# A change to a kernel

A Trainium2 kernel in Tile. Each change is traced through the code before it is run; then its result is given, and at the end why.

## The inputs

From the reference program:

~~~python
D_MODEL = 1024
BATCH = 1
SEQ = 1024
DEPTH = 1
MLA_HEADS = 8
MLA_Q_LORA = 256
MLA_KV_LORA = 128
MLA_NOPE_DIM = 64
MLA_ROPE_DIM = 32
MLA_V_DIM = 64
ROPE_THETA = 10000.0
Q_BLOCK = 128
SC_DIM = 256
SC_WIDTH = 3
SSD_HEADS = 4
SSD_HEAD_DIM = 64
SSD_GROUPS = 2
SSD_STATE = 128
SSD_CONV_WIDTH = 4
SSD_CHUNK = 128
FFN_DIM = 2816
FFN_CONV_WIDTH = 3
NORM_EPS = 1e-6
MLA_QK_DIM = MLA_NOPE_DIM + MLA_ROPE_DIM
MLA_OUT = MLA_HEADS * MLA_V_DIM
SSD_DIM = SSD_HEADS * SSD_HEAD_DIM
SSD_CONV_DIM = SSD_DIM + 2 * SSD_GROUPS * SSD_STATE
SSD_IN = SSD_DIM + SSD_CONV_DIM + SSD_HEADS
IN_WIDTHS = (MLA_Q_LORA, MLA_KV_LORA, MLA_ROPE_DIM, SC_DIM, SC_DIM, SC_DIM, SSD_IN)
IN_SPLITS = tuple(int(v) for v in np.cumsum(IN_WIDTHS)[:-1])
D_IN = sum(IN_WIDTHS)
D_MIX = MLA_OUT + SC_DIM + SSD_DIM
N_HEADS_A = 4
HEAD_DIM_A = 64
W_A = N_HEADS_A * 2 * HEAD_DIM_A
N_HEADS_B = 4
HEAD_DIM_B = D_MODEL // 8
W_B = N_HEADS_B * HEAD_DIM_B
CONV_W = 4
MLSTM_CHUNK = 64
EPS = 1e-6
def setup_inputs(seed=0):
    out = dict(first_inputs(seed))
    for name, value in second_inputs(seed + 1).items():
        if name != "x":
            out[name + "_2"] = value
    return out
def setup_inputs(seed=0):
    import zlib
    import numpy as np
    out = dict(_drawn_inputs(seed))
    spreads = {}
    factors = {'norm_ffn_pre': 2.82,
     'norm_ffn_post': 11.037,
     'mla_q_norm': 8.0,
     'mla_kv_norm': 8.0,
     'ssd_conv_b': 7.781,
     'ssd_dt_bias': 22.368,
     'ssd_norm': 30.112,
     'norm_a_2': 111.666,
     'norm_b_2': 96.828,
     'ssd_a_log': 8.0,
     'ffn_conv_b': 4.972,
     'norm_post_2': 13.955}
    for name, (base, spread) in spreads.items():
        noise = np.random.default_rng([zlib.crc32(name.encode()), seed]).standard_normal(out[name].shape)
        drawn = base * np.exp(spread * noise) if base else spread * noise
        out[name] = __import__('jax').numpy.asarray(drawn.astype(out[name].dtype))
    for name, factor in factors.items():
        out[name] = (out[name] * factor).astype(out[name].dtype)
    return out
~~~

## The kernel

This version passes the check below. Parts that the changes do not touch are left out, as marked.

~~~python
# ... lines 1 to 6 stand in the diff
from concourse import mybir
from concourse.masks import make_identity
from concourse._compat import with_exitstack
F32 = mybir.dt.float32
F32R = mybir.dt.float32r
BF16 = mybir.dt.bfloat16
I32 = mybir.dt.int32
# ... lines 14 to 17 left out
P = 128
S = 1024
D = 1024
# ... lines 21 to 26 left out
def tile_two_blocks(ctx: ExitStack, tc: tile.TileContext, A: dict, out: bass.AP):
# ... lines 28 to 31 left out
    sm = ctx.enter_context(tc.tile_pool(name="small", bufs=6))
    wp = ctx.enter_context(tc.tile_pool(name="wts", bufs=6))
    ap = ctx.enter_context(tc.tile_pool(name="arena", bufs=33))
    dp = ctx.enter_context(tc.tile_pool(name="dram", bufs=1, space=bass.MemoryType.DRAM))
    uid = [0]
    def nm(s):
        uid[0] += 1
        return f"{s}_{uid[0]}"
    def act_tile(shape, s="t", dt=F32):
        return ap.tile(shape, dt, tag="a", name=nm(s))
    def ex_tile(shape, s="ex"):
        return ap.tile(shape, F32, tag="ex", name=nm(s), bufs=4)
    def pt_tile(shape, s="pT", dt=F32):
        return ap.tile(shape, dt, tag="pT", name=nm(s), bufs=5)
    def ss_tile(shape, s="ss"):
        return ap.tile(shape, F32, tag="ssw", name=nm(s), bufs=2)
    def small(n, s="s"):
        return sm.tile([P, n], F32, tag=f"s{n}", name=nm(s))
    def mm(o, l, r, start, stop, onto=False):
        nc.tensor.matmul(o, l, r, start=start, stop=stop, skip_group_check=onto)
    def pipeline(n, stages):
        for i in range(n + max(l for l, _ in stages)):
            for lag, f in stages:
                if 0 <= i - lag < n:
                    f(i - lag)
# ... lines 57 to 74 left out
    def rstd_of(ss, n, inv, s="r"):
        r = small(n, s)
        nc.gpsimd.tensor_scalar(out=r, in0=ss, scalar1=inv, scalar2=EPS, op0=ALU.mult, op1=ALU.add)
        nc.gpsimd.tensor_tensor(out=r, in0=r, in1=nhalf.to_broadcast([P, n]), op=ALU.pow)
        return r
    def bcast(src_row, n, dst, eng=None):
        (eng or nc.gpsimd).dma_start(out=dst, in_=src_row.partition_broadcast(P) if len(src_row.shape) == 1 else src_row.to_broadcast([P, n]))
    def gain_tile(name, mk=None, eng=None):
        g = (mk or act_tile)([P, D], "g")
        bcast(A[name], D, g, eng)
        return g
    def hl_tile(shape, s="w", dt=F32R):
        return wp.tile(shape, dt, tag="hl", name=nm(s))
    def raw_tile(shape, s="raw", dt=F32):
        return wp.tile(shape, dt, tag="raw", name=nm(s), bufs=2)
    def split(raw, hi, lo, eng=nc.vector):
        nc.scalar.copy(hi, raw)
        eng.tensor_tensor(out=lo, in0=raw, in1=hi.bitcast(F32), op=ALU.subtract)
    last_load = [None]
    def wunit(srcs, kt, n, arena=False, mk_raw=None, eng=nc.vector):
        mk = act_tile if arena else hl_tile
        raw = (mk_raw or raw_tile)([P, kt, n])
        o = 0
        for s in srcs:
            w = s.shape[1]
            last_load[0] = nc.sync.dma_start(out=raw[:, :, o:o + w], in_=s.rearrange("(k p) n -> p k n", p=P))
            o += w
        hi, lo = mk([P, kt, n], "whi", F32R), mk([P, kt, n], "wlo", F32R)
        split(raw, hi, lo, eng)
        return hi, lo
    class HT:
        def __init__(self):
            self.t = {}
        def put(self, hf, j):
            if (hf, j) not in self.t:
                self.t[hf, j] = (act_tile([P, 2, 512], "hh", F32R), act_tile([P, 2, 512], "hl", F32R))
            return self.t[hf, j]
        def hi(self, hf, k):
            return self.t[hf, k // 2][0][:, k % 2, :]
        def lo(self, hf, k):
            return self.t[hf, k // 2][1][:, k % 2, :]
    def norm_stages(get, gain, H, mk=None, on_pool=0):
# ... lines 117 to 123 stand in the diff
        def n2(t):
            xt, xn, r = st[t]
            if 2 < t < on_pool:
                nc.scalar.mul(xn, xt, r)
                nc.gpsimd.tensor_tensor(out=xn, in0=xn, in1=gain, op=ALU.mult)
            else:
                nc.vector.scalar_tensor_tensor(out=xn, in0=xt, scalar=r, in1=gain, op0=ALU.mult, op1=ALU.mult)
        def n3(t):
            hf, o = t // 4, (t % 4) * P
            xn = st.pop(t)[1]
            if callable(H):
                return H(t, xn)
            for q in range(2):
                pt = p_tr([P, 4, P])
                for k in range(4):
                    nc.tensor.transpose(out=pt[:, k, :], in_=xn[:, (4 * q + k) * P:(4 * q + k + 1) * P], identity=ident)
                for j in range(2):
                    hi, lo = H.put(hf, 2 * q + j)
                    nc.scalar.copy(hi[:, :, o:o + P], pt[:, 2 * j:2 * j + 2, :])
                    nc.vector.tensor_tensor(out=lo[:, :, o:o + P], in0=pt[:, 2 * j:2 * j + 2, :],
                                            in1=hi[:, :, o:o + P].bitcast(F32), op=ALU.subtract)
        return n1, n2, n3
    tr_tag = ["tp", 2]
    def p_tr(shape=None):
        return ps.tile(shape or [P, 512], F32, tag=tr_tag[0], name=nm("tp"), bufs=tr_tag[1])
    hooks = []
    def halfway():
        if hooks:
            hooks.pop()()
# ... lines 153 to 162 left out
    def tm_mm(o, units, H, t, some=range(8)):
        hf, c = t // 4, (t % 4) * P
        ks = []
        for hi, lo in units:
            for k in range(hi.shape[1]):
# ... lines 168 to 174 left out
    class Pairs:
# ... lines 176 to 178 left out
        def __init__(self, w, cols, B, place, start=((3, 7), (1, 2), (6, 4, 5))):
            self.w, self.cols, self.B, self.place = w, cols, B, place
            self.raw, self.lhs, self.u = {}, {}, {}
            self.made = self.done = self.ready = 0
            self.seq = [(p, n) for ns in start for p in range(2) for n in ns]
            self.seq += [(p, n) for p in range(2, len(cols)) for n in (3, 7, 1, 2, 6, 4, 5)]
            self.hold = len(self.seq)
        def load(self, p):
            self.raw[p] = {}
            for q, c0 in zip((1, 3), self.cols[p]):
                r = act_tile([P, 8, P], "raw")
                nc.sync.dma_start(out=r, in_=self.w[:, c0:c0 + P].rearrange("(k p) n -> p k n", p=P))
                self.raw[p][q], self.raw[p][q + 1] = r[:, 0:4, :], r[:, 4:8, :]
        def sums(self, p, eng):
            r = self.raw[p]
            for n, x, y, op in (("S1", 3, 4, ALU.add), ("S2", "S1", 1, ALU.subtract), ("S4", 2, "S2", ALU.subtract), ("S3", 1, 3, ALU.subtract)):
                r[n] = self.place(p, n) or pt_tile([P, 4, P], n)
# ... lines 196 to 200 left out
        def operand(self, p, n):
            if n in (3, 7, 6, 5) and "S1" not in self.raw[p]:
                self.sums(p, nc.vector)
            x = self.raw[p][{1: 1, 2: 2, 4: 4, 5: "S1", 6: "S2", 7: "S3", 3: "S4"}[n]]
            w = self.lhs[p, n] = hl_tile([P, 2, 4, P], "w")
            nc.scalar.copy(w[:, 0], x)
            nc.vector.tensor_tensor(out=w[:, 1], in0=x, in1=w[:, 0].bitcast(F32), op=ALU.subtract)
            if 0 < p < len(self.cols) - 1:
# ... lines 209 to 218 left out
        def u_tile(self, n="u"):
            self.made += 1
            return (ss_tile if self.made % 3 == 0 else ex_tile)([P, S], n)
        def pieces(self, pt):
# ... lines 223 to 225 left out
            w = self.lhs.pop((p, n))
# ... lines 227 to 232 left out
                    yield
            u = self.u
            m = {2: 3, 3: 3, 7: 7}.get(n)
            if m and (p, m) not in u:
                u[p, m] = self.u_tile()
            if n == 1:
# ... lines 239 to 244 stand in the diff
                nc.scalar.copy(f(1, 0), pt)
            elif n == 2:
# ... lines 247 to 258 stand in the diff
        def step(self, pt):
            for _ in self.pieces(pt):
                pass
            return self.seq[self.done - 1]
        def result(self, p, which):
            return self.u.pop((p, (3, 7)[which]))
        def run(self, ps, done, also={}):
            due = []
            while self.done < len(self.seq):
                p, n = self.step(ps.tile([P, 512], F32, tag="m", name=nm("m")))
                if due:
                    due.pop(0)()
# ... lines 271 to 276 left out
    def tm_weights(w, cols, kc, arena=False):
        units = []
        n = sum(c1 - c0 for c0, c1 in cols)
        k = 0
        while k < 8:
            kk = min(kc, 8 - k)
            units.append(wunit([w[k * P:(k + kk) * P, c0:c1] for c0, c1 in cols], kk, n, arena))
            k += kk
        return units
    sc_bufs = [4]
    def p_sc():
        return ps.tile([P, 512], F32, tag="sc", name=nm("sc"), bufs=sc_bufs[0])
    def soft_scores(st, key, products, n, scale, least=P):
        pts, mx = [], small(2, "mx")
        for b in range(0, n, 512):
            w = min(512, n - b)
            c = max(w, least)
            pt = p_sc()
# ... lines 295 to 301 left out
        nb = small(1, "nb")
# ... lines 303 to 305 left out
    def soft_exp(st, key, ex, scale):
        pts, nb = st[key]
        sums = small(2, "sum")
        for i, (pt, b, w) in enumerate(pts):
            nc.scalar.activation(out=ex[:, b:b + w], in_=pt[:, 0:w], func=AF.Exp, scale=scale, bias=nb, accum_out=sums[:, i:i + 1])
        st[key] = (ex, sums, len(pts))
    def soft_rs(st, key):
# ... lines 313 to 315 left out
        rs = small(1, "rs")
        nc.vector.reciprocal(out=rs, in_=sums[:, 0:1])
        return ex, rs
    c1 = ExitStack()
    cp1 = c1.enter_context(tc.tile_pool(name="const1", bufs=1))
    wd = A["ffn_w_down"][0]
    KH = 11
    TX, TY = [[dp.tile([P, D], F32, name=f"{n}{k}") for k in range(KH)] for n in ("tx", "ty")]
    def down_sums():
        st = {}
        lo, hi = slice(0, 512), slice(512, 1024)
        tt = lambda o, x, y, op: nc.gpsimd.tensor_tensor(out=o, in0=x, in1=y, op=op)
        def load(k):
            st[k] = x, y = ex_tile([P, D], "wx"), ex_tile([P, D], "wy")
            with tc.issue_after(last_load[0].ins):
                nc.sync.dma_start(out=x, in_=wd[k * P:(k + 1) * P, :])
                nc.sync.dma_start(out=y, in_=wd[(KH + k) * P:(KH + k + 1) * P, :])
        def sums(k):
            x, y = st[k]
            tt(y[:, hi], y[:, hi], x[:, hi], ALU.subtract)
            tt(x[:, hi], x[:, hi], x[:, lo], ALU.subtract)
            tt(x[:, lo], y[:, hi], x[:, lo], ALU.add)
            tt(y[:, lo], y[:, lo], x[:, lo], ALU.subtract)
        def store(k):
            for dst, t_ in zip((TX[k], TY[k]), st.pop(k)):
                nc.sync.dma_start(out=dst, in_=t_)
        for i in range(KH + 2):
            for lag, f in ((2, store), (0, load), (1, sums)):
                if 0 <= i - lag < KH:
                    f(i - lag)
            yield
    feat = cp.tile([P, 14 * 8 + 4 * 44], F32, name="feat")
    with tc.tile_pool(name="psA", bufs=3, space=PSUM) as ps:
# ... lines 349 to 363 left out
        H1 = HT()
        xts = {}
        def load_x(t):
            xts[t] = ex_tile([P, D], "x")
            nc.sync.dma_start(out=xts[t], in_=x_in[t * P:(t + 1) * P, :])
        def tmp_tile(shape, s="tmp", dt=F32):
            return hl_tile(shape, s, dt) if s != 'g' else raw_tile(shape)
# ... lines 371 to 373 left out
        g_pre = tmp_tile([P, D], "g")
        bcast(A["norm_mix_pre"], D, g_pre, nc.sync)
        raws = []
        for k in range(4):
            raws.append(act_tile([P, 2, 420], "rawA"))
# ... lines 379 to 383 left out
        bcA = act_tile([P, 1024], "bcA")
# ... lines 385 to 387 left out
        bcast(A["ssd_dt_bias"], 4, bcA[:, 640:644], nc.sync)
        bcast(A["ssd_a_log"], 4, bcA[:, 644:648], nc.sync)
        bcast(A["ssd_d"], 4, bcA[:, 648:652], nc.sync)
        cqT = [(act_tile([P, 2, 512], "cqh", F32R), act_tile([P, 2, 512], "cql", F32R)) for _ in range(2)]
        ckT = (act_tile([P, S], "ckh", F32R), act_tile([P, S], "ckl", F32R))
        dtr = cp1.tile([P, 8, 4], F32, name="dtr")
# ... lines 394 to 400 stand in the diff
        sa = {}
        def a_mm(t):
            pt = ps.tile([P, 1024], F32, tag="p2", name=nm("pA"))
            tm_mm(pt[:, :420], uA, H1, t)
            sa[t] = [pt]
        def a_sq(t):
            pt = sa[t][0]
            cn = pt_tile([P, 384], "cn")
            ss = small(2)
            nc.scalar.activation(out=cn[:, 0:256], in_=pt[:, 0:256], func=AF.Square, accum_out=ss[:, 0:1])
            nc.scalar.activation(out=cn[:, 256:384], in_=pt[:, 256:384], func=AF.Square, accum_out=ss[:, 1:2])
            nc.vector.tensor_scalar(out=ss[:, 1:2], in0=ss[:, 1:2], scalar1=2.0, scalar2=None, op0=ALU.mult)
            r = rstd_of(ss, 2, 1.0 / 256)
            sa[t] += [cn, r]
        def a_nm(t):
# ... lines 416 to 420 left out
            tmp = small(32, "krt")
# ... lines 422 to 428 left out
        def a_tr(t):
            hf, o = t // 4, (t % 4) * P
            pt, cn, r, kr = sa.pop(t)
# ... lines 432 to 444 left out
        def rotary():
# ... lines 446 to 467 left out
            nc.scalar.activation(out=tt, in_=ang, func=AF.Abs)
            nc.vector.tensor_scalar(out=tt, in0=tt, scalar1=-1.0, scalar2=math.pi / 2, op0=ALU.mult, op1=ALU.add)
            nc.scalar.activation(out=c_tm, in_=tt, func=AF.Sin)
        def rotary_q():
            cst = ss_tile([P, 8, P], "cst")
# ... lines 473 to 508 left out
        def split_uA(ks):
            for k in ks:
                uA.append((act_tile([P, 2, 420], "uAh", F32R), act_tile([P, 2, 420], "uAl", F32R)))
                nc.scalar.copy(uA[k][0], raws[k])
                (nc.gpsimd if k % 2 else nc.vector).tensor_tensor(out=uA[k][1], in0=raws[k], in1=uA[k][0].bitcast(F32), op=ALU.subtract)
        zs = [act_tile([P, 4, 256], "zs") for _ in range(2)]
        def z_mm(t):
            pt = ps.tile([P, 1024], F32, tag="p2", name=nm("pz"))
            tm_mm(pt[:, :256], uz, H1, t)
# ... lines 518 to 520 left out
        def ahead(t):
            if t + 4 < NT:
                load_x(t + 4)
            if t == 1:
                uz.extend(tm_weights(w_in, [(1184, 1440)], 4))
# ... lines 526 to 531 left out
        n1(0)
        n2(0)
        split_uA(range(2))
        n3(0)
        split_uA(range(2, 4))
        rotary()
        n1 = skip0(n1)
        n2 = skip0(n2)
        n3 = skip0(n3)
        uz, rot = [], []
        pipeline(NT, [(3, a_nm), (0, n1), (1, n2), (1, n3), (2, a_mm), (1, ahead), (2, a_sq), (3, a_tr), (3, z_mm)])
        mix = {}
        def mix_alloc(j):
            mix[j] = [act_tile([P, 2, 512], "mix") for _ in range(2)]
# ... lines 546 to 550 left out
        def fm_unit(w, c0, H):
            u = ahead_w.pop(c0)
# ... lines 553 to 561 left out
        def p_ss():
            return ps.tile([P, 512], F32, tag=ss_tag[0], name=nm("ss"), bufs=ss_tag[1])
        g = {}
        for n_ in ("dt", "adt", "dfs", "dte", "dec", "tm"):
            g[n_] = cp1.tile([P, 8, 4], F32, name=f"ssd_{n_}")
# ... lines 567 to 601 left out
        def s_a(i):
            c, gi = ssteps[i]
            cs = slice(c * P, (c + 1) * P)
            xsT, BT = xbc[gi], xbc[2 + gi]
            w1 = ss_tile([P, 8, P], "ssw")
            Bt, xdt, xdte, xsD = [w1[:, k, :] for k in range(4)]
            w2 = ss_tile([P, 8, P], "ssw")
            sd[i] = (w1, w2)
            for e in range(2):
                h = 2 * gi + e
                nc.vector.tensor_scalar(out=w2[:, e, :], in0=triU, scalar1=g["adt"][:, c, h:h + 1], scalar2=None, op0=ALU.mult)
# ... lines 613 to 623 left out
        def s_b(i):
# ... lines 625 to 627 left out
            w1, w2 = sd[i]
# ... lines 629 to 635 left out
        def s_c(i):
            w1, w2 = sd[i]
            nc.gpsimd.tensor_tensor(out=w2[:, 4:6, :], in0=w2[:, 2:4, :], in1=w1[:, 4, :].unsqueeze(1).to_broadcast([P, 2, P]), op=ALU.mult)
        def s_d(i):
# ... lines 640 to 642 left out
            w1, w2 = sd[i]
# ... lines 644 to 668 left out
        def s_e(c):
            y = zs[c // 4][:, c % 4, :]
            junk = pt_tile([P, 256], "junk")
            ss = small(1)
# ... lines 673 to 685 left out
        NQ = 8
# ... lines 687 to 693 left out
        def load_kv():
            raw = ex_tile([P, 8, 2, 64], "rawkv")
# ... lines 696 to 703 left out
        def load_q(g):
            raw = raw_tile([P, 2, 4, P])
# ... lines 706 to 792 left out
        for q in range(ns):
            fast = q < NQ
            t0 = 2 * q if fast else 2 * NQ + 4 * (q - NQ)
# ... lines 796 to 808 left out
        cols = [1440 + m * P for m in (0, 2, 4, 1, 3, 5)] + [c0 + i * P for i in range(2) for c0 in (672, 928, 416)]
# ... lines 810 to 812 left out
        for n_, m in enumerate((0, 2, 4)):
# ... lines 814 to 820 left out
        for n_, f in enumerate(dense):
# ... lines 822 to 830 left out
            if n_ in (7, 8):
                load_q(n_ - 7)
                k_tiles(n_ - 7, 0)
    with ExitStack() as ph:
# ... lines 835 to 840 left out
        at = {}
# ... lines 842 to 846 left out
        def a_exp(i, e):
            soft_exp(at, (i, e), ex_tile([P, S]), MLA_SCALE)
# ... lines 849 to 853 left out
        def a_tp(i, e):
            pr, qt = asteps[i]
            ex = at.pop((i, e))[0]
            tl = []
            for b in range(0, qt + 1, 4):
# ... lines 859 to 862 left out
                pT = pt_tile([P, 4, P])
# ... lines 864 to 875 left out
        def a_out(i):
            pr, qt = asteps[i]
            o = (qt % 4) * P
            nc.scalar.copy(mix[pr // 2][qt // 4][:, pr % 2, o:o + P], at.pop(i)[:, 0:P])
        na = len(asteps)
        ss_tag[:] = ["ss", 1]
# ... lines 882 to 914 left out
    x1d = dp.tile([S, D], F32, name="x1d")
    x2d = dp.tile([S, D], F32, name="x2d")
    with ExitStack() as ph:
# ... lines 918 to 920 left out
        def load_out(wname, k0, eng=lambda k: nc.vector):
            return [wunit([A[wname][0][k * P:(k + 1) * P, :]], 1, 1024, arena=k >= k0, mk_raw=act_tile, eng=eng(k)) for k in range(8)]
        def out_proj(mixed, uo, gain, src, dst, extra, order, late=()):
            st = {}
            def o_split(t):
                c = slice((t % 4) * P, (t % 4 + 1) * P)
                sh = [pt_tile([P, 4, P], "sh", F32R) for _ in range(2)]
                sl = act_tile([P, 8, P], "sl", F32R)
# ... lines 929 to 934 left out
            def o_mm(t):
                sh, sl = st[t]
                last = dst is out2 and t == order[-1]
                c2 = [slice(n * 512, (n + 1) * 512) for n in range(2)]
                pt = [p2()] * 2 if not last else [p2() for _ in range(2)]
# ... lines 940 to 945 left out
                st[t] = (c2, pt, last)
            def o_post(t):
                c2, pt, last = st[t]
                xt = ex_tile([P, D], "xr")
                nc.gpsimd.dma_start(out=xt, in_=src[t * P:(t + 1) * P, :])
                o = [ex_tile([P, D], "xo")] * 2 if not last else [ex_tile([P, D], "xo") for _ in range(2)]
                s2 = small(2)
                ss = [small(1) for _ in range(2)] if last else [s2[:, n:n + 1] for n in range(2)]
                for n, c in enumerate(c2):
                    nc.scalar.activation(out=o[n][:, c], in_=pt[n][:, c], func=AF.Square, accum_out=ss[n])
                    nc.vector.tensor_tensor(out=o[n][:, c], in0=pt[n][:, c], in1=gain[:, c], op=ALU.mult)
                nc.gpsimd.tensor_tensor(out=ss[0], in0=ss[0], in1=ss[1], op=ALU.add)
                r = rstd_of(ss[0], 1, 1.0 / D)
                for n, c in enumerate(c2):
                    nc.vector.scalar_tensor_tensor(out=o[n][:, c], in0=o[n][:, c], scalar=r, in1=xt[:, c], op0=ALU.mult, op1=ALU.add)
                    if last:
                        (nc.sync, nc.scalar)[n].dma_start(out=dst[t * P:(t + 1) * P, c], in_=o[n][:, c])
                if not last:
                    nc.gpsimd.dma_start(out=dst[t * P:(t + 1) * P, :], in_=o[0])
                st[t] = o
            pipeline(NT, [(lag, lambda i, f=f: f(order[i])) for lag, f in extra(lambda t: st.pop(t)[0]) + [(0, o_split), (1, o_mm), (1, o_post)] + late])
        uo = load_out("w_out", 3, lambda k: (nc.gpsimd, nc.vector)[k % 2])
        g_post = gain_tile("norm_mix_post", ss_tile)
        g_ffn = gain_tile("norm_ffn_pre", ss_tile)
        HB = {}
        xp = ph.enter_context(tc.tile_pool(name="ffn_x", bufs=1))
        def block_put(key, j):
            if (key, j) not in HB:
                HB[key, j] = (act_tile([P, 2, 512], "hh", F32R), act_tile([P, 2, 512], "hl", F32R))
# ... lines 975 to 980 left out
        def to_blocks(t, xn):
            c = slice((t % 4) * P, (t % 4 + 1) * P)
            pts = []
            for q in range(2):
                pt = p_tr([P, 4, P])
                for k in range(4):
                    nc.tensor.transpose(out=pt[:, k, :], in_=xn[:, (4 * q + k) * P:(4 * q + k + 1) * P], identity=ident)
                pts.append(pt)
            for j in range(2):
                v1, v2 = [pt[:, 2 * j:2 * j + 2, :] for pt in pts]
                if t >= 4:
                    if j not in T1:
                        T1[j] = raw_tile([P, 2, 512])
                    nc.scalar.copy(T1[j][:, :, c], v1)
                    block_split("22", j, v2, c)
                    t3 = pt_tile([P, 2, P], "t3")
# ... lines 997 to 1002 left out
        def to_ffn(get):
            n1, n2, n3 = norm_stages(get, g_ffn, to_blocks)
            return [(2, lead), (3, lead), (3, n2), (3, n3), (2, n1)]
        T2 = []
        def blocks(c):
            f = lambda key, j: [x.bitcast(F32)[:, :, c] for x in HB[key, j]]
            tt = lambda eng, o, x, y, op: eng.tensor_tensor(out=o, in0=x, in1=y, op=op)
            for j in range(2):
                if j == len(T2):
                    T2.append(ex_tile([P, 2, 512], "T2"))
                (h2, l2), t1, t2 = f("22", j), T1[j][:, :, c], T2[j][:, :, c]
                block_split("T1", j, t1, c)
                tt(nc.vector, t2, h2, t1, ALU.subtract)
                tt(nc.vector, t2, t2, l2, ALU.add)
                block_split("T2", j, t2, c)
                h2, l2 = f("21", j)
                tt(nc.gpsimd, t2, h2, t2, ALU.subtract)
                tt(nc.gpsimd, t2, t2, l2, ALU.add)
                block_split("T4", j, t2, c)
        up = Pairs(A["ffn_w_up"][0], [(p * P, 2816 + p * P) for p in range(22)], HB, lambda p, n: xp.tile([P, 4, P], F32, name="S1") if (p, n) == (1, "S1") else None)
        def lead(t):
            if t == 3:
                pt = p2()
                for e in range(2):
                    up.step(pt[:, e * 512:(e + 1) * 512])
        out_proj(mix, uo, g_post, x_in, x1d, to_ffn, (4, 5, 6, 7, 0, 1, 2, 3), [(1, lambda t: up.prime() if t == 3 else None)])
    gd = [dp.tile([P, S], F32, name=f"gd{m}") for m in range(22)]
    w2 = A["w_in_2"][0]
    H3 = HT()
    groups = [(2 * i, min(2, KH - 2 * i)) for i in range(6)]
    A11, A12, A21, A22 = 0, 1, 2, 3
    gq, wb, ready = {}, {}, {}
    def tt(eng, o, x, y, op=ALU.add):
        eng.tensor_tensor(out=o, in0=x, in1=y, op=op)
    SUB = ALU.subtract
    def load_g(key, i):
        hf, kh = divmod(key, 2)
        k0, n = groups[i]
        t_ = pt_tile([P, 1, 512], "g") if n == 1 else act_tile([P, 2, 512], "g") if key != A22 else (ex_tile if i < 4 else ss_tile)([P, 2, 512], "g")
        for e in range(n):
            nc.sync.dma_start(out=t_[:, e, :], in_=gd[kh * KH + k0 + e][:, hf * 512:(hf + 1) * 512])
        gq[key, i] = t_
    def loads(q, i):
# ... lines 1046 to 1052 stand in the diff
            nc.sync.dma_start(out=t_, in_=wd[r:r + m * P, n * 512:(n + 1) * 512].rearrange("(k p) n -> p k n", p=P))
        else:
            src, n = {4: (TY, 0), 5: (TX, 1), 6: (TX, 0), 7: (TY, 1)}[q]
            for e in range(m):
                nc.sync.dma_start(out=t_[:, e, :], in_=src[k0 + e][:, n * 512:(n + 1) * 512])
    def operands(q, i):
        n = groups[i][1]
        l = gq[{1: A11, 5: A21, 6: A21, 4: A22, 7: A22, 2: A12, 3: A12}[q], i]
        other = {5: A22, 6: A11, 7: A21, 3: A21}.get(q)
        if other is not None:
            tt(nc.vector, l, l, gq[other, i], ALU.add if q == 5 else SUB)
        parts = []
        for x, mk in ((l, lambda: act_tile([P, n, 512], "g", F32R)), (wb.pop((q, i)), lambda: hl_tile([P, n, 512]))):
            hi, lo = mk(), mk()
            nc.scalar.copy(hi, x)
            tt(nc.vector, lo, x, hi.bitcast(F32), SUB)
            parts += [hi, lo]
        ready[q, i] = parts
    dorder = [(q, i) for q in (1, 5, 6, 4, 7, 2, 3) for i in range(6)]
    LOAD = 5
    with ExitStack() as ph:
        ps = ph.enter_context(tc.tile_pool(name="psU", bufs=8, space=PSUM, reuse_waits="tile"))
        acc = {}
        def taps(p, which):
            u, m = up.result(p, which), 22 * which + p
            a = acc[p, which] = up.u_tile("acc")
            nc.scalar.activation(out=a, in_=u, func=AF.Identity, scale=f_ffn(2, m), bias=f_ffn(3, m))
            conv_taps(a, u, f_ffn, 3, m)
        def gated(p):
            ag, au = acc.pop((p, 0)), acc.pop((p, 1))
# ... lines 1083 to 1085 left out
        blocks(slice(0, 3 * P))
        blocks(slice(3 * P, 4 * P))
        first = {(21, 2): lambda: [loads(*x) for x in dorder[:3]],
                 (21, 6): lambda: ([loads(*x) for x in dorder[3:LOAD]], operands(*dorder[0])),
                 (21, 4): lambda: operands(*dorder[1])}
        up.run(ps, lambda p: [lambda: taps(p, 1), lambda: taps(p, 0), lambda: None, lambda: gated(p)], first)
    with ExitStack() as ph:
        ps = ph.enter_context(tc.tile_pool(name="psF", bufs=8, space=PSUM, reuse_waits="tile"))
        def p_acc():
            return ps.tile([P, 512], F32, tag="acc", name=nm("acc"))
        yq = {}
        def y_tiles(q):
            ts_ = [act_tile([P, 2, 512], "y") for _ in range(2)]
            yq[q] = [ts_[t // 2][:, t % 2, :] for t in range(4)]
            return yq[q]
        def rows_of(q, t, pt):
            c = lambda n: (yq.get(n) or y_tiles(n))[t]
            add = lambda o, x: tt(nc.vector, o, pt, x)
# ... lines 1104 to 1108 left out
                add(c(6), c(5))
            elif q == 7:
                add(c(4), c(4))
                add(c(5), c(5))
            elif q == 2:
                add(c(1), c(1))
# ... lines 1115 to 1148 stand in the diff
        for n_, (q, i) in enumerate(dorder):
# ... lines 1150 to 1165 stand in the diff
                c = slice(t * P, (t + 1) * P)
                mm(pts[t], lh[:, k, c], rh[:, k, :], (j, k) == (0, 0) and q != 7, False, q == 7)
                mm(pts[t], lh[:, k, c], rl[:, k, :], False, False, q == 7)
                mm(pts[t], ll[:, k, c], rh[:, k, :], False, j == 5, q == 7)
                if by_token and (j, k) == some[-1]:
                    rows_of(q, t, pts[t])
                    finish(t, 0, 1)
            if i == 5:
                for t in range(0 if q == 3 else 4):
# ... lines 1175 to 1185 stand in the diff
    oaT = []
    oad, yad = [[dp.tile([P, S], F32, name=f"{n}{h}") for h in range(4)] for n in ("oad", "yad")]
    vd, od, sod = [[dp.tile([S, 256], F32, name=f"{n}{pr}") for pr in range(2)] for n in ("vd", "od", "sod")]
    qkd = [dp.tile([P, 4, S], F32, name=f"qkd{pr}") for pr in range(2)]
    zbd = [dp.tile([P, 2, S], F32, name=f"zbd{pr}") for pr in range(2)]
    gd2 = {n: [dp.tile([P, S], F32, name=f"{n}{d}") for d in range(8)] for n in ("ga", "gb")}
    c2 = ExitStack()
    cp2 = c2.enter_context(tc.tile_pool(name="const2", bufs=1, reuse_waits="tile"))
    with ExitStack() as ph:
# ... lines 1195 to 1201 left out
        def unit_half(o, w, hf, ks=range(8)):
            hi, lo = w
            for k in ks:
                mm(o, hi[:, k, :], H3.hi(hf, k), k == 0, False)
                mm(o, hi[:, k, :], H3.lo(hf, k), False, False)
                mm(o, lo[:, k, :], H3.hi(hf, k), False, k == 7)
        def fm_job(c0, sink, halves=(0, 1)):
            def run(u):
                for hf in halves:
                    o = p_sc()
# ... lines 1212 to 1216 left out
            return lambda: wunit([w2[:, c0:c0 + P]], 8, P), run
        def tm_job(c0, sink):
            def run(u):
                for t in range(NT):
                    o = p_sc()
                    for k in range(0, 8, 2):
                        tm_mm(o[:, 0:256], u, H3, t, (k, k + 1))
# ... lines 1224 to 1226 left out
            return lambda: tm_weights(w2, [(c0, c0 + 256)], 4), run
        def jobs(js):
            nxt = js[0][0]()
            for i, (_, run) in enumerate(js):
# ... lines 1231 to 1233 left out
                yield from run(cur)
        p_tp()
        bc2 = ss_tile([P, 1024], "bc2")
# ... lines 1237 to 1252 left out
        ROWS = ((slice(0, 64), slice(64, 128), 64), (slice(64, 128), slice(0, 64), 0))
        def dqk_tile(rows):
            t_ = act_tile([P, 2, 512], "dqk", F32R)
            if rows:
                for e, (_, o, _) in enumerate(ROWS):
# ... lines 1258 to 1261 left out
        def k_tiles(hf, i):
            t_ = KH[hf, i] = [dqk_tile(j) for j in range(2)]
            seqi = pt_tile([P, 512], "seqi", I32)
            nc.gpsimd.iota(seqi, pattern=[[1, 512]], base=hf * 512, channel_multiplier=0)
            for e, (_, _, z) in enumerate(ROWS):
# ... lines 1267 to 1348 left out
            def f(hf, o):
                q1, q2 = QH[hf]
                for e, (v, u, z) in enumerate(ROWS):
                    nc.scalar.copy(q1[v, e, :], o[v])
                    nc.vector.tensor_tensor(out=q1[u, e, :], in0=o[v], in1=q1[v, e, :].bitcast(F32), op=ALU.subtract)
                    nc.gpsimd.tensor_copy(q2[v, e, :], q1[v, e, :].bitcast(F32))
                    nc.gpsimd.memset(q2.bitcast(F32)[z:z + 1, e, :], sl8)
                    nc.gpsimd.tensor_scalar(out=q2[z + 32:z + 33, e, :], in0=KH[hf, 0][1].bitcast(F32)[z:z + 1, e, :], scalar1=-sl8, scalar2=1.0, op0=ALU.mult, op1=ALU.mult)
            return f
        def k_sink(h):
            def f(hf, o):
                k1, k2 = KH[hf, h % 2]
                for e, (v, u, _) in enumerate(ROWS):
                    nc.scalar.copy(k1[v, e, :], o[v])
                    nc.vector.tensor_tensor(out=k2[v, e, :], in0=o[v], in1=k1[v, e, :].bitcast(F32), op=ALU.subtract)
                    nc.scalar.copy(k1[u, e, :], o[v])
            return f
        def keep_rows(dst):
            def f(t, o):
                v = act_tile([P, 256], "vo")
                nc.scalar.copy(v, o[:, 0:256])
                nc.sync.dma_start(out=dst[t * P:(t + 1) * P, :], in_=v)
# ... lines 1371 to 1373 left out
        def project_va(j, t):
            n = 264 if j == 0 else 256
            if t // 2 not in VA:
                VA[t // 2] = act_tile([P, 2, 512], "va")
            pt = p_sc()
            tm_mm(pt[:, :n], uv[j], H3, t)
            nc.scalar.copy(VA[t // 2][:, t % 2, j * 256:(j + 1) * 256], pt[:, 0:256])
# ... lines 1381 to 1389 stand in the diff
                o = p_sc()
                unit_half(o, w, hf)
                sink(hf, o)
        q_tiles(1)
        k_tiles(1, 0)
        KH[1, 1] = KH[1, 0]
# ... lines 1396 to 1406 left out
        def d_scores(i, e):
            h, qt = dsteps[i]
            c = slice(qt % 4 * P, (qt % 4 + 1) * P)
            soft_scores(dt_, (i, e), lambda b: [(q[:, e, c], k[:, e, :]) for q, k in zip(QH[qt // 4], KH[b // 512, h % 2])], (qt + 1) * P, 0.125, 256)
        def d_exp(i, e):
            soft_exp(dt_, (i, e), ex_tile([P, S], "dex") if e == 0 else ss_tile([P, S], "dex"), 0.125)
# ... lines 1413 to 1420 left out
        def d_tp(i):
            qt = dsteps[i][1]
            pp = dt_.pop((i, "p"))
            tl = []
            for b in range(0, qt + 1, 4):
# ... lines 1426 to 1429 left out
                pT = pt_tile([P, 4, P])
# ... lines 1431 to 1433 left out
        def d_av(i):
            h, qt = dsteps[i]
            tl = dt_.pop((i, "T"))
# ... lines 1437 to 1440 left out
        def d_sq(i):
            pav = dt_[i, "o"]
            on = sm.tile([P, P], F32, tag="on", name=nm("on"), bufs=2)
            ss = small(1)
            nc.scalar.activation(out=on, in_=pav[:, 0:P], func=AF.Square, accum_out=ss)
            dt_[i, "o"] = (pav, on, rstd_of(ss, 1, 1.0 / P))
# ... lines 1447 to 1450 left out
        def d_out(i):
            h, qt = dsteps[i]
            tp = p_tp()
            nc.tensor.transpose(out=tp[:, 0:P], in_=dt_.pop((i, "o")), identity=ident)
# ... lines 1455 to 1465 left out
        B = {(key, j): H3.t[hf, q + j] for key, hf, q in (("11", 0, 0), ("21", 0, 2), ("22", 1, 2)) for j in range(2)}
        tt = lambda eng, o, x, y, op: eng.tensor_tensor(out=o, in0=x, in1=y, op=op)
        ADD, SUB = ALU.add, ALU.subtract
        def parts(key, j):
            return [x.bitcast(F32) for x in (H3.t[1, j] if key == "12" else B[key, j])]
        def block_of(key, j, x):
            hi, lo = B[key, j] = (act_tile([P, 2, 512], "hh", F32R), act_tile([P, 2, 512], "hl", F32R))
# ... lines 1473 to 1475 left out
        def block_T3():
            for j in range(2):
                (h, l), (h2, l2) = parts("22", j), parts("12", j)
                R.append(raw_tile([P, 2, 512]))
                tt(nc.gpsimd, R[j], h, h2, SUB)
                yield
                tt(nc.gpsimd, R[j], R[j], l, ADD)
                yield
                tt(nc.gpsimd, R[j], R[j], l2, SUB)
                block_of("T3", j, R[j])
                yield
        def block_T2():
            for j in range(2):
                h, l = parts("11", j)
                tt(nc.gpsimd, R[j], R[j], h, ADD)
                yield
                tt(nc.gpsimd, R[j], R[j], l, ADD)
                block_of("T2", j, R[j])
                yield
        def blocks_T14():
            for j in range(2):
                (h, l), t_ = parts("22", j), act_tile([P, 2, 512], "T1")
                tt(nc.vector, t_, h, R[j], SUB)
                tt(nc.vector, t_, t_, l, ADD)
                (h, l) = parts("21", j)
                tt(nc.gpsimd, R[j], h, R[j], SUB)
                tt(nc.gpsimd, R[j], R[j], l, ADD)
# ... lines 1503 to 1506 left out
        def place(p, n):
            if p == 0:
                if not Sp:
                    Sp.extend(hl_tile([P, 2, 4, P], "S", F32) for _ in range(2))
                i = ("S1", "S2", "S3", "S4").index(n)
                return Sp[i // 2][:, i % 2]
            return act_tile([P, 4, P], "S1") if (p, n) == (1, "S1") else None
        zu = Pairs(w2, zcols, B, place, ((1, 2), (3, 7), (6,), (4,), (5,)))
        zu.hold = 2
        def first_products():
            zu.load(1)
            zu.hold = 6
            for _ in range(NP):
                yield from zu.pieces(p_sc())
        tq = itertools.chain(block_T3(), block_T2())
        fill = jobs(heads)
        for i in range(nd + 4):
            if i < nd and i % 8 == 0:
                oaT.append(act_tile([P, S], "oaT"))
                if i == 24:
                    fill = itertools.chain(fill, first_products())
            def adv(j):
                n_ = rate[i // 8] if i < nd else DR
                for _ in range(n_ * (j + 1) // 4 - n_ * j // 4):
# ... lines 1531 to 1564 left out
        for _ in fill:
            pass
        zu.hold = len(zu.seq)
        for _ in tq:
# ... lines 1569 to 1571 left out
    def fetch(br, i, hf):
        if (br, i) not in mw:
            mw[br, i] = wunit([A[("w_a_2", "w_b_2")[br]][0][:, i * 256:(i + 1) * 256]], 4, 256, br == 1 and i > 0)
        if (br, i, hf) not in mgate:
            t_ = mgate[br, i, hf] = act_tile([P, 2, 512], "sg")
# ... lines 1577 to 1579 left out
    def load_ya():
        for hf in range(2):
            for j in range(2):
                t_ = ya[hf, j] = act_tile([P, 2, 512], "ya")
# ... lines 1584 to 1586 left out
        for (hf, j), t_ in ya.items():
            split(t_, *Y[0].put(hf, j))
    ld = {}
    def m_load(pr, c):
        cs = slice(c * P, (c + 1) * P)
        qk = pt_tile([P, 4, P], "qk")
        nc.sync.dma_start(out=qk, in_=qkd[pr][:, :, cs])
        vz = act_tile([P, 2, 385], "vz")
# ... lines 1595 to 1604 left out
    with ExitStack() as ph:
        ps = ph.enter_context(tc.tile_pool(name="psH", bufs=8, space=PSUM, reuse_waits="tile"))
        def act_store(p, which, func, dst):
            def f():
                t_ = zu.result(p, which)
                nc.scalar.activation(out=t_, in_=t_, func=func)
                nc.sync.dma_start(out=dst, in_=t_)
            return f
        def conv_store(p, which, m, dst):
            def f():
                t_ = zu.result(p, which)
                a = zu.u_tile("acc")
                nc.scalar.activation(out=a, in_=t_, func=AF.Identity, scale=f_qk(3, m))
                conv_taps(a, t_, f_qk, 4, m)
                nc.scalar.activation(out=a, in_=a, func=AF.Silu)
                nc.sync.dma_start(out=dst, in_=a)
            return f
        def gate_store(p, which, h):
            def f():
                t_ = zu.result(p, which)
                o = zu.u_tile("oa")
                nc.sync.dma_start(out=o, in_=oad[h])
                nc.scalar.activation(out=t_, in_=t_, func=AF.Silu)
                nc.gpsimd.tensor_tensor(out=t_, in0=t_, in1=o, op=ALU.mult)
                nc.sync.dma_start(out=yad[h], in_=t_)
# ... lines 1630 to 1643 left out
        def out_gate(pr, hf):
            t_, rows = [], slice(hf * 512, (hf + 1) * 512)
# ... lines 1646 to 1649 left out
                nc.scalar.activation(out=t_[0], in_=t_[0], func=AF.Sigmoid)
                nc.sync.dma_start(out=sod[pr][rows, :].rearrange("(t p) d -> p t d", p=P), in_=t_[0])
            return [load, gate]
        zu.run(ps, after, {(len(zcols) - 1, 2): early_loads, (len(zcols) - 1, 6): split_ya})
    with ExitStack() as ph:
        ps = ph.enter_context(tc.tile_pool(name="psG", bufs=2, space=PSUM, reuse_waits="tile"))
# ... lines 1656 to 1661 stand in the diff
                for x in steps[n:n + 2]:
                    fetch(*x)
                u, sg = mw[br, i], mgate.pop((br, i, hf))
                if br == 0:
                    mg[i][hf] = act_tile([P, 2, 512], "mg")
                for e in range(2):
# ... lines 1668 to 1680 left out
        fill = merge([(0, i, hf) for i in range(4) for hf in range(2)] + [(1, i, 0) for i in range(4)], p_sc)
        def adv(n):
            for _ in range(n):
                next(fill, None)
        st = {}
        CS = [C, act_tile([P, 2, 129], "ml_C1")]
        def s0(pr, c):
# ... lines 1688 to 1693 left out
            Dm = st["D", pr, c] = pt_tile([P, 2, P], "Dm")
# ... lines 1695 to 1697 left out
        def s1(pr, c):
            qk, vz = ld[pr, c]
            nc.vector.memset(vz[:, :, 128:129], 1.0)
            ws = ex_tile([P, 1024], "mlw")
# ... lines 1702 to 1708 left out
            nc.vector.scalar_tensor_tensor(out=Sm, in0=pS[:, 0:256].rearrange("p (a b) -> p a b", b=P), scalar=KS,
                                           in1=st.pop(("D", pr, c)), op0=ALU.mult, op1=ALU.mult)
# ... lines 1711 to 1714 left out
        def s2(pr, c):
# ... lines 1716 to 1749 left out
            ss = small(2)
            for e in range(2):
                ue = nd[:, e, 0:128]
                nc.vector.scalar_tensor_tensor(out=ue, in0=ue, scalar=dn[:, e, 0:1], in1=vz[:, e, 129:257], op0=ALU.mult, op1=ALU.mult)
                nc.scalar.activation(out=tin[:, e, 0:128], in_=ue, func=AF.Square, accum_out=ss[:, e:e + 1])
            rr = rstd_of(ss, 2, 1.0 / P)
# ... lines 1756 to 1759 left out
        def s3(pr, c):
            ws, nd = st.pop((pr, c))
            _, vz = ld.pop((pr, c))
# ... lines 1763 to 1769 left out
            cs = slice((c % 4) * P, (c % 4 + 1) * P)
            split(yb, *[x[:, :, cs] for x in Y[1].put(c // 4, pr)])
        nt = len(turns)
        for i in range(nt + 4):
            if 0 < i and i + 1 < nt:
                m_load(*turns[i + 1])
            for (lag, f), n in zip(((0, s0), (4, s3), (1, s1), (2, s2)), RATE):
                if 0 <= i - lag < nt:
                    f(*turns[i - lag])
                adv(n if i < nt else n + (lag in (4, 2)))
        for _ in fill:
            pass
    c2.close()
    with ExitStack() as ph:
# ... lines 1784 to 1788 left out
        for _ in merge([(1, i, 1) for i in range(4)], p_half):
            pass
        out_proj(mg, uo2, g_o2, x2d, out2, lambda get: [], range(NT), [])
# ... lines 1792 to 1798 left out
def kernel(**inputs):
    import concourse.bacc as _bacc
    from concourse.bass_utils import run_bass_kernel_spmd as _run
    nc = _bacc.Bacc("TRN2", target_bir_lowering=False, num_devices=1)
    arrays, args = {}, {}
    for name in _INS:
        a = np.ascontiguousarray(inputs[name])
        arrays[f"in_{name}_dram"] = a
        args[name] = nc.dram_tensor(f"in_{name}_dram", a.shape, mybir.dt.from_np(a.dtype), kind="ExternalInput").ap()
    out = nc.dram_tensor("out_0_dram", (1, S, D), F32, kind="ExternalOutput").ap()
# ... lines 1809 to 1812 left out
~~~

## The check

Each version is built for the chip and then run in the instruction-level simulator with its race detector on. The run must end, and the outputs must be finite and agree with the reference within bounds. A version can fail by a data race, a semaphore race, a deadlock, NaN or inf, wrong values, a read of memory that it has not written, or a refusal by the build. The simulator fills memory that was never written with NaN and refuses most reads of bytes that still belong to an earlier tile. Tile gives a tile its slot at its first write; tiles of one tag take their slots in the order in which the code first writes them, while other ready work may be reordered; a deadlock over slots is found when the kernel is built.

## Change 1, to the kernel above

~~~diff
--- before.py
+++ after.py
@@ -1,6 +1,6 @@
 import itertools
 import math
-from contextlib import ExitStack
+from contextlib import ExitStack, nullcontext
 import numpy as np
 import concourse.bass as bass
 import concourse.tile as tile
@@ -117,7 +117,7 @@
         st = {}
         def n1(t):
             xt = get(t)
-            xn = (mk or ex_tile)([P, D], "xn")
+            xn = mk(t) if mk else ex_tile([P, D], "xn")
             ss = small(1)
             nc.scalar.activation(out=xn, in_=xt, func=AF.Square, accum_out=ss)
             st[t] = (xt, xn, rstd_of(ss, 1, 1.0 / D))
@@ -239,6 +239,7 @@
                 u[p, 1] = raw_tile([P, 512]) if p > 1 or self.seq[0] != (0, 1) else self.u_tile()
             f = lambda q, h: u[p, q][:, h * 512:(h + 1) * 512]
             add = lambda o, x: nc.vector.tensor_tensor(out=o, in0=pt, in1=x, op=ALU.add)
+            last = p == len(self.cols) - 1
             if n in (3, 7):
                 nc.scalar.copy(f(n, 1), pt)
             elif n == 1:
@@ -247,12 +248,12 @@
                 add(f(3, 0), f(1, 0))
             elif n == 6:
                 add(f(1, 0), f(1, 0))
-                nc.gpsimd.tensor_tensor(out=f(7, 1), in0=f(7, 1), in1=f(1, 0), op=ALU.add)
+                (nc.vector if last else nc.gpsimd).tensor_tensor(out=f(7, 1), in0=f(7, 1), in1=f(1, 0), op=ALU.add)
             elif n == 4:
                 add(f(7, 0), f(7, 1))
             else:
                 add(f(1, 0), f(1, 0))
-                add(f(7, 1), f(7, 1))
+                self.tail = add(f(7, 1), f(7, 1))
                 t_ = u.pop((p, 1))
                 nc.gpsimd.tensor_tensor(out=f(3, 1), in0=f(3, 1), in1=t_[:, 0:512], op=ALU.add)
             yield
@@ -394,7 +395,7 @@
         krp = [cp1.tile([P, 64], F32, name=f"krp{i}") for i in range(2)]
         for i in range(2):
             nc.vector.memset(krp[i], 0.0)
-        n1, n2, n3 = norm_stages(lambda t: xts.pop(t), g_pre, H1, ss_tile, 8)
+        n1, n2, n3 = norm_stages(lambda t: xts.pop(t), g_pre, H1, lambda t: ss_tile([P, D], "xn"), 8)
         trig = act_tile([P, 6, 8, 16], "trig")
         ang, rn, tt, c_tm, s_tm, ns_tm = [trig[:, i] for i in range(6)]
         CS = act_tile([P, S], "CS")
@@ -1046,7 +1047,7 @@
         for key in {1: (A11,), 5: (A21, A22), 2: (A12,)}.get(q, ()):
             load_g(key, i)
         k0, m = groups[i]
-        t_ = wb[q, i] = (raw_tile if i % 3 == 2 else lambda shape: act_tile(shape, "raw"))([P, m, 512])
+        t_ = wb[q, i] = {2: raw_tile, 5: lambda shape: pt_tile(shape, "raw")}.get(i, lambda shape: act_tile(shape, "raw"))([P, m, 512])
         if q in (1, 2, 3):
             kh, n = {1: (0, 0), 2: (1, 0), 3: (1, 1)}[q]
             r = (kh * KH + k0) * P
@@ -1115,34 +1116,36 @@
             else:
                 add(c(6), c(6))
         fin = {}
-        def f_1(t, ys, g1):
-            xt = ex_tile([P, D], "xr")
+        def f_x(t):
+            mk = ex_tile if t not in (2, 3) else lambda shape, n: hl_tile(shape, n, F32)
+            xt = mk([P, D], "xr")
             nc.sync.dma_start(out=xt, in_=x1d[t * P:(t + 1) * P, :])
-            o = ex_tile([P, D], "xo")
-            ss = small(2)
-            for n in range(2):
-                nc.scalar.activation(out=o[:, n * 512:(n + 1) * 512], in_=ys[n], func=AF.Square, accum_out=ss[:, n:n + 1])
+            fin[t] = (xt, mk([P, D], "xn"), small(2))
+        def f_half(t, n, y):
+            xt, xn, ss = fin[t]
+            c = slice(n * 512, (n + 1) * 512)
+            nc.scalar.activation(out=xn[:, c], in_=y, func=AF.Square, accum_out=ss[:, n:n + 1])
+            tt(nc.vector, y, y, gains[0][:, c], ALU.mult)
+        def f_1(t, ys):
+            for n in range(2 if t >= 4 else 1):
+                f_half(t, 1 - n, ys[1 - n])
+            ss = fin[t][2]
             nc.gpsimd.tensor_tensor(out=ss[:, 0:1], in0=ss[:, 0:1], in1=ss[:, 1:2], op=ALU.add)
-            fin[t] = (xt, o, rstd_of(ss[:, 0:1], 1, 1.0 / D), ys)
-        def f_2(t, g1):
-            xt, o, r, ys = fin[t]
+            fin[t] = (*fin[t], rstd_of(ss[:, 0:1], 1, 1.0 / D), ys)
+        def f_2(t):
+            xt, xn, _, r, ys = fin[t]
             for n in range(2):
                 c = slice(n * 512, (n + 1) * 512)
-                nc.vector.scalar_tensor_tensor(out=o[:, c], in0=ys[n], scalar=r, in1=g1[:, c], op0=ALU.mult, op1=ALU.mult)
-            nc.gpsimd.tensor_tensor(out=o, in0=o, in1=xt, op=ALU.add)
-            fin[t] = o
-        FIN = ((0, lambda t: f_1(t, [yq[4][t - 4], yq[5][t - 4]] if t >= 4 else [yq[1][t], yq[6][t]], gains[0])),
-               (1, lambda t: f_2(t, gains[0])), (2, lambda t: m1(t)), (3, lambda t: m2(t)), (4, lambda t: m3(t)))
+                nc.vector.scalar_tensor_tensor(out=xt[:, c], in0=ys[n], scalar=r, in1=xt[:, c], op0=ALU.mult, op1=ALU.add)
+            nc.scalar.dma_start(out=x2d[t * P:(t + 1) * P, :], in_=xt)
+        FIN = ((0, lambda t: f_1(t, [yq[4][t - 4], yq[5][t - 4]] if t >= 4 else [yq[1][t], yq[6][t]])),
+               (1, f_2), (2, lambda t: norm[0](t)), (3, lambda t: norm[1](t)), (4, lambda t: norm[2](t)))
         gains, norm = [], []
-        m1 = lambda t: norm[0](t)
-        m2 = lambda t: norm[1](t)
-        m3 = lambda t: norm[2](t)
-        def finish(s_, t0, every):
+        def finish(s_, t0, every, lags=(0, 1, 2, 3, 4)):
             for lag, f in FIN[::-1]:
                 t, r = divmod(s_ - lag, every)
-                if r == 0 and 0 <= t < 4:
+                if r == 0 and 0 <= t < 4 and lag in lags:
                     f(t0 + t)
-        p_acc(), p_acc()
         tr_tag[:] = ["acc", 8]
         G = 2
         banks = {}
@@ -1150,16 +1153,26 @@
             if n_ + LOAD < len(dorder):
                 loads(*dorder[n_ + LOAD])
             if n_ + 2 < len(dorder):
-                operands(*dorder[n_ + 2])
+                with tc.issue_after(up.tail.ins) if n_ < 4 else nullcontext():
+                    operands(*dorder[n_ + 2])
             if i == 0:
                 pts = banks[q] = banks.pop(6) if q == 7 else [p_acc() for _ in range(4)]
             by_token = q == 3 and i >= 6 - G
             if q in (2, 3):
-                finish((6 if q == 3 else 0) + i - 1, 4, 2)
+                s_ = (6 if q == 3 else 0) + i
+                if s_ % 2 == 0 and s_ < 8:
+                    f_x(4 + s_ // 2)
+                finish(s_ - 1, 4, 2)
+            if n_ == len(dorder) - 4:
+                uv = [tm_weights(w2, [(1280, 1536)], 4, arena=True)]
             if n_ == len(dorder) - 2:
-                uv = [tm_weights(w2, [(1280, 1536)], 4, arena=True)]; uv.insert(0, tm_weights(w2, [(1024, 1280), (4608, 4616)], 3))
+                uv.insert(0, tm_weights(w2, [(1024, 1280), (4608, 4616)], 3))
             if by_token and i < 5:
                 continue
+            if by_token:
+                for t in range(4):
+                    f_x(t)
+                    f_half(t, 0, yq[1][t])
             some = [(j, k) for j in (range(6 - G, 6) if by_token else (i,)) for k in range(groups[j][1])]
             for t, (j, k) in ([(t, x) for t in range(4) for x in some] if by_token else [(t, x) for x in some for t in range(4)]):
                 lh, ll, rh, rl = ready[q, j]
@@ -1175,11 +1188,7 @@
                     rows_of(q, t, pts[t])
                 if q == 7:
                     gains += [gain_tile("norm_ffn_post", ss_tile), gain_tile("norm_pre_2", ss_tile)]
-                    n1_, n2_, n3_ = norm_stages(lambda t: fin[t], gains[1], H3)
-                    def n1d(t):
-                        n1_(t)
-                        nc.scalar.dma_start(out=x2d[t * P:(t + 1) * P, :], in_=fin[t])
-                    norm += [n1d, n2_, n3_]
+                    norm += norm_stages(lambda t: fin[t][0], gains[1], H3, lambda t: fin[t][1])
         tr_tag[:] = ["tp", 2]
     LAM0 = 0.8 - 0.6 * math.exp(-0.0)
     KS = 128.0 ** -0.5
@@ -1381,9 +1390,11 @@
             if j == 0:
                 nc.vector.tensor_tensor(out=gts[:, t, :], in0=pt[:, 256:264], in1=bc2[:, 256:264], op=ALU.add)
         for i in range(8):
-            if i < 5:
-                finish(4 + i, 0, 1)
             project_va(1 - i // 4, 4 + i % 4)
+            if i < 4:
+                finish(4 + i, 0, 1, (1, 2, 3))
+            if 3 <= i < 7:
+                finish(1 + i, 0, 1, (4,))
         first_units = [wunit([w2[:, c0:c0 + P]], 8, P, True) for c0 in (0, 512)]
         def half_units(hf):
             for w, sink in zip(first_units, (q_sink(0), k_sink(0))):
@@ -1656,6 +1667,7 @@
         pj_bufs[0] = 4
         RATE = (1, 1, 1, 1)
         sc_bufs[0] = 2
+        p_sc()
         mg = [[None] * 2 for _ in range(4)]
         def merge(steps, ps_tile):
             for n, (br, i, hf) in enumerate(steps):
~~~

### Trace

1. Hunks, in order.
- Import: adds `nullcontext`.
- `norm_stages`: `mk` now takes `t`, not a shape.
- `Pairs.pieces`: the `(7,1)` add for the last pair moves to VectorE, and `self.tail` keeps the last VectorE add.
- First norm: passes `lambda t: ss_tile([P, D], "xn")`.
- `loads`: `wb` takes tag `raw` for i=2, `pT` for i=5, and the arena otherwise.
- Finish: `f_x`, `f_half`, `f_1`, `f_2`. Tokens 2 and 3 take `xt` and `xn` from tag `hl`, the others from `ex`. The unwritten `p_acc(), p_acc()` are removed.
- Main loop: `issue_after(up.tail.ins)` for n_<4, calls to `f_x`, and `uv[1]` made two trips earlier.
- `norm`: uses `fin[t][0]` and `fin[t][1]`. The x2d store moves to `f_2`.
- Projection loop: `finish` takes lags and follows `project_va`.
- `p_sc()` is added in the psG phase.

2. `mk`. The first norm's lambda accepts `t`. `to_ffn` passes no `mk`, so it gets `ex_tile([P, D], "xn")`. The new norm returns `fin[t][1]`, set by `f_x`. When `norm[0]` runs at lag 2, `fin[t]` is the five-tuple from `f_1`, whose first two items are still `xt, xn`. Names hold.

3. `self.tail = add(...)`. The lambda returns what `tensor_tensor` returns, and `.ins` is read from it as `last_load[0].ins` is read elsewhere. The n=5 branch runs last in `seq` for the last pair, so `up.tail` exists before n_=0. Each engine op in `operands` gets an edge only on the tail's engine, VectorE. Could the edge point backwards? `operands(*dorder[0])` and `[1]` run earlier, outside the block; those inside are traced after the tail. No cycle here.

4. `wb` for i=5. `groups[5] = (10, 1)`, so the tile is [P,1,512], which is 2 KiB and the size of a `pT` slot [P,4,P]. `load_g` for i=5 also uses `pT` with five slots, holding a key until its consumers are done. A11, A21, A22 and A12 at i=5 are at most three or four live at once: A11 is needed until q=6, A21 until q=3, A22 until q=7, and A12 is loaded in q=2. With LOAD=5, (6,5) is loaded at n_=12 with A11, A21 and A22 live: a fourth slot. (4,5) is loaded at n_=18, when operands(6,5), at n_=15, has already consumed its `wb`. A11's last user is also operands(6,5). This fits.

5. Finish for tokens 4..7. In q=2, s_=0,2,4 call `f_x(4..6)`, and q=3 i=0 gives s_=6 and `f_x(7)`. `finish(s_-1, 4, 2)` reaches lag 0 for t=0 at s_-1=0, one trip after `f_x(4)`. The write precedes the read. `f_half` scales y in place after Square reads it; `f_2` then computes `ys*r + xt` into `xt`. That is y·gain·r + x, as before. The in-place VectorE write after the ScalarE read is a dependency Tile tracks on the same tile.

6. Token 0..3 values. At n_=41, `f_half(t, 0, yq[1][t])` uses yq[1], final since q=2. Later `f_1` for t<4 runs `range(1)` with n=0, so it does `f_half(t, 1, ys[1])` on yq[6]. Each half is done once. The sums fit `ss` of two columns.

7. Now `hl` slots. `wp` has `bufs=6` and `hl_tile` gives no other count, so there are six slots. `operands` writes two per trip through `lambda: hl_tile([P, n, 512])`. With `dorder` of 42, n_=38 makes (3,4) and n_=39 makes (3,5). For q=3 with G=2, i=4 meets `if by_token and i < 5: continue`, so all four tiles stay in use until the last matmuls at n_=41.

8. Next writers of `hl`. At n_=40, `uv.insert(0, tm_weights(w2, [(1024, 1280), (4608, 4616)], 3))` runs with `arena=False`, hence `hl_tile`. With kc=3, k goes 0, 3, 6: units of 3, 3 and 2, and each writes `hi` and `lo`. That is six tiles, the whole tag. At n_=41, `f_x(2)` and `f_x(3)` and the `f_half` calls behind them write four more, after those in code order.

9. Does anything free `uv[0]` before `f_x(2)` needs a slot? The (3,4) and (3,5) tiles go after the matmuls, but the uv tiles come first and take those slots plus the two from (3,3). The first `f_x(2)` tile, `xt`, therefore takes a slot of `uv[0]`, which is released only after all readers of `uv[0]`.

10. Readers of `uv[0]`: `tm_mm(pt[:, :n], uv[j], H3, t)` with j=0. The printed loop calls `project_va(1 - i // 4, 4 + i % 4)`, so j=0 comes at i=4..7 for tokens 4..7. `VA[t // 2]` and `gts[:, t, :]` serve all tokens, so calls for t=0..3 must follow; those lines are not printed. They read H3 half 0, columns of tokens 2 and 3, written by `norm[2]` from `fin[2][1]` and `fin[3][1]`, the very `hl` tiles that wait.

11. The cycle: `f_x(2)`'s load waits for the release of `uv[0]`; the release waits for `project_va(0, 2)`; that waits for H3 of token 2; that waits for `f_x(2)`. With only the printed calls, the order is still bad: `finish(1+i, ..., (4,))` places n3(2) at i=5, ahead of `project_va(0, 6)` and `(0, 7)`, which must release the slot. Reordering could rescue that case, but not the calls for tokens 0..3. The old code took `xr` and `xo` from `ex`, so no such wait existed.

12. Remaining places. The `x2d` store on the ScalarE queue reads `xt` after the VectorE write, which Tile orders; `norm` only reads `xt`. `finish(4+i)` with lags 1..3 covers t=3 at i=0 through lag 3 at i=2; lag 4 runs s_=4..7 for t=0..3. Complete. `p_sc()` and the removed `p_acc()` calls write nothing, so they take no slot.

13. Weighing: arithmetic and names come out right. The slot order in `hl`, six uv tiles ahead of four finish tiles whose results the uv readers need, closes a circular wait independent of timing. It rests on projections for tokens 0..3 in unprinted lines, which the full `VA` requires. The forecast is a deadlock over slots found at the build.

Verdict before the run: it deadlocks (chance of passing: 14 in 100).

### Result

The version deadlocked.

~~~text
DeadlockException: Deadlock detected!
Tile bc2_2131_11167 (needed by I-11168, InstDMACopy from kernel.py::81) is waiting for a slot of tag 'ssw' of pool 'arena' (bufs=2); all of that tag's slots are held by g_1997_10474, g_1998_10476.
Tile xr_2116_11029 (needed by I-11030, InstDMACopy from kernel.py::1122) is waiting for a slot of tag 'hl' of pool 'wts' (bufs=6); all of that tag's slots are held by whi_2100_10981, whi_2103_10988, whi_2106_10995, wlo_2101_10982, wlo_2104_10989, wlo_2107_10996.
Tile raw_2208_11931 (needed by I-11932, InstDMACopy from kernel.py::100) is waiting for a slot of tag 'raw' of pool 'wts' (bufs=2); all of that tag's slots are held by raw_2202_11919, raw_2205_11925.
If the tiles on a line above must be live at the same time, raise bufs= for their tag or give some of them another tag.
  line 1821, in kernel: with tile.TileContext(nc, schedule_with_timeline_sim=True) as tc:
~~~

## Trying a fix

Steps 8 to 11 found this: `xr_2116` is token 2's `xt`, blocked by the six `hl` tiles of `uv[0]`, 2100 to 2107. The `bc2` and `raw_2208` lines likely follow from it. A repair can write the finish tiles of tokens 2 and 3, `xn` included, before `uv[0]`.

~~~diff
--- before.py
+++ after.py
@@ -1166,6 +1166,4 @@
             if n_ == len(dorder) - 4:
                 uv = [tm_weights(w2, [(1280, 1536)], 4, arena=True)]
-            if n_ == len(dorder) - 2:
-                uv.insert(0, tm_weights(w2, [(1024, 1280), (4608, 4616)], 3))
             if by_token and i < 5:
                 continue
@@ -1174,4 +1172,5 @@
                     f_x(t)
                     f_half(t, 0, yq[1][t])
+                uv.insert(0, tm_weights(w2, [(1024, 1280), (4608, 4616)], 3))
             some = [(j, k) for j in (range(6 - G, 6) if by_token else (i,)) for k in range(groups[j][1])]
             for t, (j, k) in ([(t, x) for t in range(4) for x in some] if by_token else [(t, x) for x in some for t in range(4)]):
~~~

In `hl`, tokens 2 and 3 now take the slots of (3,3) and (3,4), which free without them. `uv[0]` then takes (3,5)'s slots and those of the two tokens. `project_va(0, 4)` therefore waits for the later `norm[2](2)` and `norm[2](3)`, which need no `uv[0]` and transpose into tag `tp`, not `sc`, so reordering can serve them. A left-out line sharing a tag, or a race hidden by the deadlock, remains the risk; a pass is likelier than not. Chance of passing: 77 in 100.

The patched version passed the check.

The pass shows that the cycle is gone once the tiles of tokens 2 and 3 come before `uv[0]` in `hl`; the patched version was not run on a chip. It does not show that a repair must do this: the message also names a larger `bufs` or another tag. The patch cures the cycle and keeps the change's tags. In return `uv[0]` is made a trip later, and four of its six tiles wait for those tokens' slots. That `bc2` and `raw_2208` followed was a guess; it is borne out in that neither blocks now.

## Why change 1 failed

The rule, that a tile waits for a free slot of its tag, comes from the message, and tiles of one tag take slots in the order in which the code first writes them. A tile must therefore not have to wait for the slot of a tile whose release needs its own result. Before the change the finish took `xr` and `xo` from `ex`, so it never queued behind `uv[0]`.

On a chip. The build stops while the instructions are being ordered, so no program exists and nothing reaches a chip.

The trace in hindsight. The forecast was right, and steps 7 to 10 decided it. The trace did not see the `ssw` link: `bc2` waits for what are likely the two gains, which the finish of tokens 2 and 3 still reads. That link alone closes no cycle: the patched version keeps it and passed. Step 10 inferred the calls for tokens 0 to 3 from unprinted lines. Step 11's "Reordering could rescue that case" was a guess; the patched version leans on reordering of that kind, since `project_va(0, 4)` is written before the `norm[2]` calls of tokens 2 and 3 that free its weights' slots, and it passed. No waiting line names the `pT` count of step 4 or the edge of step 3, and the patched version passed with both in place.

To carry over. When a change moves tiles to another tag, list the tiles written to that tag just before them and count these against `bufs`; then check whether the readers that free those slots depend on the moved tiles, through data or through a slot of a second tag.
